# A change to a kernel

A Trainium2 kernel in raw Bass. Each change is traced through the code before it is run; then its result is given, and at the end why.

## The inputs

From the reference program:

~~~python
D_MODEL = 2048
BATCH = 1
SEQ = 256
DEPTH = 1
DEC_BATCH = 8
DEC_SEQ = 1
PAST_LEN = 2048
PAGE_SIZE = 128
GLA_HEADS = 4
GLA_DK = (D_MODEL // 2) // GLA_HEADS
GLA_DV = D_MODEL // GLA_HEADS
GLA_RANK = 16
GLA_TAU = 16
GLA_CHUNK = 64
CONV_DIM = D_MODEL
CONV_WIDTH = 3
PEER_HEADS = 8
N_KEYS = 128
N_EXPERTS = N_KEYS * N_KEYS
PEER_TOPK = 16
DQ_HALF = 128
PEER_BLOCK = 128
EPS = 1e-6
W_IN_WIDTHS = (GLA_HEADS * GLA_DK, GLA_HEADS * GLA_DK, GLA_HEADS * GLA_DV, GLA_HEADS * GLA_DV,
               GLA_RANK, CONV_DIM, CONV_DIM, CONV_DIM, D_MODEL, D_MODEL)
D_IN = sum(W_IN_WIDTHS)
kernel_name = "gla_shortconv_peer_hybrid_step"
_drawn_inputs = setup_inputs
def setup_inputs(seed: int = 0) -> dict:
    key = jax.random.key(seed)
    ks = jax.random.split(key, 20)
    nrm = jax.random.normal
    f32 = jnp.float32
    return {
        "x_prompt": nrm(ks[0], (BATCH, SEQ, D_MODEL), f32),
        "x_sample": nrm(ks[1], (DEC_BATCH, DEC_SEQ, D_MODEL), f32),
        "state_gla": 0.5 * nrm(ks[2], (DEPTH, DEC_BATCH, GLA_HEADS, GLA_DK, GLA_DV), f32),
        "state_conv": nrm(ks[3], (DEPTH, DEC_BATCH, CONV_WIDTH - 1, CONV_DIM), f32),
        "norm1_g": 1.0 + 0.02 * nrm(ks[4], (DEPTH, D_MODEL), f32),
        "w_in": nrm(ks[5], (DEPTH, D_MODEL, D_IN), f32) * D_MODEL ** -0.5,
        "w_alpha_up": nrm(ks[6], (DEPTH, GLA_RANK, GLA_HEADS * GLA_DK), f32) * GLA_RANK ** -0.5,
        "b_alpha": 1.0 + 0.1 * nrm(ks[7], (DEPTH, GLA_HEADS * GLA_DK), f32),
        "gla_norm_g": 1.0 + 0.02 * nrm(ks[8], (DEPTH, GLA_HEADS * GLA_DV), f32),
        "conv_w": nrm(ks[9], (DEPTH, CONV_WIDTH, CONV_DIM), f32) * CONV_WIDTH ** -0.5,
        "conv_b": 0.02 * nrm(ks[10], (DEPTH, CONV_DIM), f32),
        "w_out": nrm(ks[11], (DEPTH, D_MODEL, D_MODEL), f32) * D_MODEL ** -0.5,
        "norm2_g": 1.0 + 0.02 * nrm(ks[12], (DEPTH, D_MODEL), f32),
        "w_query": nrm(ks[13], (DEPTH, D_MODEL, PEER_HEADS * 2 * DQ_HALF), f32) * D_MODEL ** -0.5,
        "sub_keys": nrm(ks[14], (DEPTH, 2, N_KEYS, DQ_HALF), f32) * DQ_HALF ** -0.5,
        "expert_u": nrm(ks[15], (DEPTH, N_EXPERTS, D_MODEL), f32) * D_MODEL ** -0.5,
        "expert_v": 0.1 * nrm(ks[16], (DEPTH, N_EXPERTS, D_MODEL), f32),
        "norm_f_g": 1.0 + 0.02 * nrm(ks[17], (D_MODEL,), f32),
    }
def setup_inputs(seed=0):
    import zlib
    import numpy as np
    out = dict(_drawn_inputs(seed))
    spreads = {}
    factors = {'gla_norm_g': 8.0, 'conv_b': 5.646, 'norm2_g': 8.0, 'norm_f_g': 2.823}
    for name, (base, spread) in spreads.items():
        noise = np.random.default_rng([zlib.crc32(name.encode()), seed]).standard_normal(out[name].shape)
        drawn = base * np.exp(spread * noise) if base else spread * noise
        out[name] = __import__('jax').numpy.asarray(drawn.astype(out[name].dtype))
    for name, factor in factors.items():
        out[name] = (out[name] * factor).astype(out[name].dtype)
    return out
~~~

## The kernel

This version passes the check below. Parts that the changes do not touch are left out, as marked.

~~~python
from contextlib import ExitStack
import concourse.bass as bass
from concourse import mybir
F32 = mybir.dt.float32
F32R = mybir.dt.float32r
U32 = mybir.dt.uint32
ALU = mybir.AluOpType
ACT = mybir.ActivationFunctionType
AX_X = mybir.AxisListType.X
P = 128
EPS = 1e-6
CHUNK = 128
TAU = 16.0
ONE = 1
NEG_BIG = -3.0e38
def hybrid_step(nc, x_prompt, x_sample, state_gla, state_conv, norm1_g, w_in, w_alpha_up, b_alpha,
                gla_norm_g, conv_w, conv_b, w_out, norm2_g, w_query, sub_keys, expert_u, expert_v,
                norm_f_g, y_prompt, y_sample, gla_prompt, conv_prompt, gla_sample, conv_sample):
    D = x_prompt.shape[2]
    TP, TS = x_prompt.shape[1], x_sample.shape[0]
    T = TP + TS
    KT = D // P
    H, DK, DV = state_gla.shape[2:]
    KD = DK // P
    HV = DV // P
    RANK = w_alpha_up.shape[1]
    NKEY = sub_keys.shape[2]
    PH, TOPK = 8, 16
    assert T == 2 * P + TS and KD == 2 and HV == 4 and TS * TOPK == P and NKEY == P
    COL_K = H * DK
    COL_V = 2 * H * DK
    COL_R = COL_V + H * DV
    COL_ALR = COL_R + H * DV
    COL_CB = COL_ALR + RANK
    COL_CC, COL_CX, COL_GA, COL_GB = (COL_CB + D * j for j in (1, 2, 3, 4))
    SIX = (COL_R, COL_GA, COL_CB, COL_CC, COL_CX, COL_GB)
    B_Q, B_K, B_V, B_SIX = 1, 1 + H * KD, 1 + 2 * H * KD, 1 + 2 * H * KD + KT
    SIX_PER_HEAD = 2 * 6 * 2
    B_OUT = B_SIX + H * SIX_PER_HEAD
    B_QRY = B_OUT + KT
    B_END = B_QRY + 2 * PH
    N_PAR = 5 * H + 3
    N_CONSTS, N_LATE_CONSTS = 22, 12
    N_LINKS = 17
    POSTS = 2 * 4 * 2
    def posts(n0):
        n = min(max(n0 + 1 - B_V, 0), KT)
        for b in range(min(max(n0 + 1 - B_SIX, 0), H * SIX_PER_HEAD)):
            n += (b // 2) % 6 not in (2, 3)
        return n + max(n0 + 1 - B_OUT, 0)
# ... lines 51 to 54 left out
    wqry = w_query.rearrange("o (k p) n -> p (o k) n", p=P)
# ... lines 56 to 60 left out
    with ExitStack() as ctx:
        top = (nc.sbuf_base + 63) // 64 * 64
        where = [top]
        def sb_at(name, shape, dt, at):
            return nc.alloc_sbuf_tensor_at(name, shape, dt, offset=at)
        def room(nbytes):
            at = where[0]
            where[0] += (nbytes + 31) // 32 * 32
            assert where[0] <= nc.sbuf_usable_end, (where[0], nc.sbuf_usable_end)
            return at
        def size(shape):
            n = 4
            for s in shape[1:]:
                n *= s
            return n
        def sb(name, shape, dt=F32):
            return sb_at(name, shape, dt, room(size(shape)))
        def sem(name):
            return ctx.enter_context(nc.semaphore(name))
# ... lines 80 to 93 left out
        at_act = where[0]
        act_hi = sb("act_hi", [P, KT, T], F32R)
        act_lo = sb("act_lo", [P, KT, T], F32R)
        at_raw = where[0]
        raw = [sb(f"raw{s}", [P, KT, P]) for s in range(4)]
        at_w = where[0]
        w_hi = [sb(f"w_hi{s}", [P, KT, P], F32R) for s in range(2)]
        w_lo = [sb(f"w_lo{s}", [P, KT, P], F32R) for s in range(2)]
        at_qk = room(4 * KT * T)
# ... lines 103 to 116 left out
        S = sb("S", [P, KD, DV])
# ... lines 118 to 126 left out
        N_S = 8
# ... lines 128 to 147 left out
        bank = [ctx.enter_context(nc.psum_tensor(f"bank{b}", [P, 512], F32)) for b in range(8)]
        ACC, MISC, OB, KV0, KV1, OS = 0, 2, 3, 4, 5, 6
# ... lines 150 to 153 left out
        h2T = sb("h2T", [P, KT, T])
# ... lines 155 to 177 left out
        own_s = sb("own_s", [P, 2, PH])
        N_BLK = 2 * PH
        idx_all = sb("idx_all", [P, N_BLK * TOPK], U32)
        g_all = sb("g_all", [P, N_BLK * TOPK])
        w_all = sb("w_all", [P, N_BLK * TOPK])
        idx_s = sb("idx_s", [P, PH], U32)
        g_s = sb("g_s", [P, PH])
        w_s = sb("w_s", [P, PH])
        N_DIAG = 8
        diag = [sb(f"diag{s}", [P, P]) for s in range(N_DIAG)]
        diag_s = [sb(f"diag_s{s}", [P, TS]) for s in range(PH)]
        RING = 8
        ring_at = [at_act + s * size([P, D]) for s in range(4)] + [at_w + s * size([P, D]) for s in range(4)]
        ring = [sb_at(f"ring{s}", [P, D], F32, at) for s, at in enumerate(ring_at)]
        g_row = sb("g_row", [P, D])
        xslot = [sb_at(f"xslot{s}", [P, KT, P], F32, at_qk + s * size([P, D])) for s in range(3)]
        xs_rep = sb_at("xs_rep", [P, D], F32, at_h2T)
        gf_row = sb_at("gf_row", [P, D], F32, at_h2T + size([P, D]))
        y_tok = x2_tok
        S_U, S_V = 10, 12
        ROWS = 3
        QUERIES = {1: (5, 6), 2: (7,)}
        def on_pe(g, s):
            return s % 2 == 0 if g < N_BLK - 1 else s % 3 == 0 and s < 15
        ORDER = (0, 2, 1)
        def sum_bank(t):
            return 0 if t == 1 else 4
        U_, V_, US_, VS_ = "u", "v", "us", "vs"
        turn_of, done_at = {}, {}
        n_by = {"dot": 0, "dve": 0, "pe": 0}
        order_of = []
# ... lines 209 to 211 left out
                    order_of.append((U_, g, s, "dot"))
                if g > 0:
                    order_of.append((V_, g - 1, s, "pe" if on_pe(g - 1, s) else "dve"))
                if g == S_U and s % 2:
                    order_of.append((US_, 0, s // 2, "dot"))
                if g == S_V and s % 2:
                    order_of.append((VS_, 0, s // 2, "pe"))
        for n, (kind, g, s, who) in enumerate(order_of):
            n_by[who] += 1
            turn_of[kind, g, s] = n
            done_at[n] = (who, n_by[who])
        diag_free = [done_at[n][1] for n, (kind, _, _, who) in enumerate(order_of) if kind == V_ and who == "pe"]
        def ring_slot(kind, g, s):
            return turn_of[kind, g, s] % RING
        def landed(kind, g, s):
            return 16 * (turn_of[kind, g, s] // RING + 1)
        def eaten(kind, g, s):
            return done_at[turn_of[kind, g, s]][1]
        v_dram = nc.dram_tensor("v_samples", [TS, D], F32, kind="Internal").ap()
        consts = sem("consts")
        x_in = [sem(f"x_in{t}") for t in range(3)]
        par_in = sem("par_in")
        conv_in = sem("conv_in")
        keys_in = sem("keys_in")
        wau_in = sem("wau_in")
        par_T = sem("par_T")
        par_ready = sem("par_ready")
        raw_in = [sem(f"raw_in{s}") for s in range(4)]
        hi_done = sem("hi_done")
        lo_done = sem("lo_done")
        mm_done = sem("mm_done")
        acc_read = sem("acc_read")
# ... lines 244 to 291 left out
        soft_e = sem("soft_e")
        spread_mm = sem("spread_mm")
        retrieved = sem("retrieved")
        row_in = sem("row_in")
        h2_ready = sem("h2_ready")
        rep_mm = sem("rep_mm")
        rep_ready = sem("rep_ready")
        ring_in = [sem(f"ring_in{s}") for s in range(RING)]
        u_used = sem("u_used")
        pe_used = sem("pe_used")
        dve_used = sem("dve_used")
        q_s_ready = sem("q_s_ready")
        xslot_in = [sem(f"xslot_in{s}") for s in range(3)]
        h2_turned = sem("h2_turned")
        h2T_ready = sem("h2T_ready")
        sc_mm = sem("sc_mm")
        sc_ready = sem("sc_ready")
        rstd_ready = sem("rstd_ready")
        pick_ready = sem("pick_ready")
        wide_ready = sem("wide_ready")
        s_scores = sem("s_scores")
        s_picked = sem("s_picked")
        gelu_done = sem("gelu_done")
        w_ready = sem("w_ready")
        ws_gelu = sem("ws_gelu")
# ... lines 317 to 330 left out
        def m_at(k):
            return k // 4 * 2 + k % 4 // 2 * (KT // 2) + k % 2
        M = KD * TS
        S_BLOCK = [1 + 5 * (m // 4) + m % 4 for m in range(M)]
        OS_BLOCK = [5 * b + 5 for b in range(M // 4)]
        def s_pair(m):
            return 2 * (m % 4) + m // 8, m // 4 % 2
        def kv_at(m):
            return v_row[m % 4] if s_pair(m)[1] else kv_even
        def raw_slot(n0):
            return n0 % 4, n0 // 4 + 1
        def raw_loads(n0, i, L):
            return 16 * raw_slot(n0)[1] + i * (16 * (L // 4))
        Q_SLOTS = ("x0", "x1", "x2", "r1", "r2", "r3", "r0", "x1", "x2", "r1", "r2", "r3", "r0", "x1", "x2", "r1")
        Q_NTH = [Q_SLOTS[:j].count(Q_SLOTS[j]) for j in range(2 * PH)]
        Q_LAST = [max((z for z in range(j) if Q_SLOTS[z] == Q_SLOTS[j]), default=None) for j in range(2 * PH)]
        def last_raw(s):
            return B_QRY - 1 - (B_QRY - 1 - s) % 4
        def q_buf(j):
            s = int(Q_SLOTS[j][1])
            return raw[s] if Q_SLOTS[j][0] == "r" else xslot[s]
        def q_landed(j):
            s = int(Q_SLOTS[j][1])
            if Q_SLOTS[j][0] == "r":
                return raw_in[s], 16 * (last_raw(s) // 4 + Q_NTH[j] + 2)
            return xslot_in[s], 16 * (Q_NTH[j] + 1)
        @block.sync
        def _(sp):
            for counter in from_one:
                sp.sem_inc(counter, ONE)
            for t in range(2):
                sp.dma_start(x_tok[:, t, :], x_p[:, t, :]).then_inc(x_in[t], 16)
            sp.dma_start(x_tok[0:TS, 2, :], x_s).then_inc(x_in[2], 16)
            n_par = 0
            for h in range(H):
                r = 20 * h
                span = slice(h * DV, (h + 1) * DV)
                for src in (gla_norm_g[:, span], conv_w[0, 0:1, span], conv_w[0, 1:2, span],
                            conv_w[0, 2:3, span], conv_b[:, span]):
                    sp.dma_start(prow[r:r + HV, :], src.rearrange("o (r c) -> (o r) c", c=P)).then_inc(par_in, 16)
                    r += HV
                    n_par += 1
            for r, src in ((80, norm1_g), (80 + KT, norm2_g), (80 + 2 * KT, b_alpha)):
                rows = src.shape[1] // P
                sp.dma_start(prow[r:r + rows, :], src.rearrange("o (r c) -> (o r) c", c=P)).then_inc(par_in, 16)
                n_par += 1
            assert n_par == N_PAR
            sp.dma_start(crow[0:2 * TS, :], state_conv.rearrange("o j s d -> (o j s) d")).then_inc(conv_in, 16)
            sp.dma_start(krow[:], sub_keys.rearrange("o s n d -> n (o s) d")).then_inc(keys_in, 16)
            sp.dma_start(wau[0:RANK, :], w_alpha_up.rearrange("o r n -> (o r) n")).then_inc(wau_in, 16)
            sp.dma_start(conv_sample.rearrange("o j s d -> (o j) s d")[:, 0, :],
                         state_conv.rearrange("o j s d -> (o j) s d")[:, 1, :]).then_inc(conv_copy, 16)
            def load(n0, src, i=0, L=0):
                s = raw_slot(n0)[0]
                if n0 >= 4:
                    sp.wait_ge(lo_done, n0 - 3 + i * L)
                sp.dma_start(raw[s][:], src).then_inc(raw_in[s], 16)
            load(0, win[:, :, COL_ALR:COL_ALR + P])
            for n in (1, 2, 3):
# ... lines 390 to 394 left out
            with sp.Fori(0, H) as i:
                for b in range(SIX_PER_HEAD):
                    cg, t, half = b // 12, (b // 2) % 6, b % 2
                    load(B_SIX + b, win[:, :, bass.ds(SIX[t] + (2 * cg + half) * P + i * DV, P)], i, 24)
            for j in range(KT):
                if j == 4:
                    sp.wait_ge(mm_done, B_OUT + 1)
                load(B_OUT + j, wout[:, :, j * P:(j + 1) * P])
            sp.wait_ge(cleared, 1)
            sp.wait_ge(x2_in, 32)
            sp.dma_start(g_row[:], norm2_g.partition_broadcast(P).rearrange("p o d -> p (o d)")).then_inc(row_in, 16)
            sp.wait_ge(al_done, 2 * KT)
            for j in range(2 * PH):
                s = int(Q_SLOTS[j][1])
                if Q_LAST[j] is not None:
                    sp.wait_ge(mm_done, B_QRY + Q_LAST[j] + 1)
                elif Q_SLOTS[j][0] == "r":
                    sp.wait_ge(lo_done, last_raw(s) + 1)
                sp.dma_start(q_buf(j)[:], wqry[:, :, j * P:(j + 1) * P]).then_inc(q_landed(j)[0], 16)
            sp.wait_ge(mm_done, B_END)
            sp.dma_start(gf_row[:], norm_f_g.partition_broadcast(P)).then_inc(row_in, 16)
            for nth, t in enumerate(ORDER):
                sp.wait_ge(y_ready, nth + 1)
                out, src = ((y_prompt.rearrange("b (t p) d -> p (b t) d", p=P)[:, t, :], y_tok[:, t, :]) if t < 2
                            else (y_sample.rearrange("b s d -> (b s) d"), y_tok[0:TS, 2, :]))
                sp.dma_start(out, src).then_inc(y_out, 16)
            sp.wait_ge(conv_copy, 16)
            sp.wait_ge(y_out, 48)
        @block.gpsimd
        def _(pool):
            g = nc.gpsimd
            n = 0
            def made(ins):
                nonlocal n
                n += 1
                ins.then_inc(consts, 1)
            def ones_where(out, pattern, base, mult, first=None):
                made(g.memset(out, 0.0))
                pool.wait_ge(consts, n)
                made(g.affine_select(out=out, in_=out, compare_op=ALU.not_equal, fill=1.0, base=base,
                                     pattern=pattern, channel_multiplier=mult))
            ones_where(ident[:], [[-1, P]], 0, 1)
            ones_where(eye8[:], [[1, TS], [-1, TS]], 0, 0)
            made(g.memset(causal[:], 1.0))
            pool.wait_ge(consts, n)
            made(g.affine_select(out=causal[:], in_=causal[:], compare_op=ALU.is_ge, fill=0.0, base=0,
                                 pattern=[[1, P]], channel_multiplier=-1))
            def sample_rows(m, pat, mult, width):
                made(g.memset(m[:], 1.0))
                pool.wait_ge(consts, n)
                made(g.affine_select(out=m[:], in_=m[:], compare_op=ALU.is_ge, fill=0.0, base=0,
                                     pattern=[[pat, width]], channel_multiplier=mult))
                pool.wait_ge(consts, n)
                made(g.affine_select(out=m[:], in_=m[:], compare_op=ALU.is_ge, fill=0.0, base=TOPK - 1,
                                     pattern=[[-pat, width]], channel_multiplier=-mult))
            sample_rows(gather8, -TOPK, 1, TS)
            made(g.memset(own16[:], 0.0))
            for j in range(TS):
                pool.wait_ge(consts, n)
                made(g.affine_select(out=own16[:], in_=own16[:], compare_op=ALU.not_equal, fill=1.0,
                                     base=-TOPK * j, pattern=[[-1, TOPK]], channel_multiplier=1))
            made(g.memset(same_h[:], 1.0))
            pool.wait_ge(consts, n)
            made(g.affine_select(out=same_h[:], in_=same_h[:], compare_op=ALU.is_ge, fill=0.0, base=0,
                                 pattern=[[-TS, PH]], channel_multiplier=1))
            pool.wait_ge(consts, n)
            made(g.affine_select(out=same_h[:], in_=same_h[:], compare_op=ALU.is_ge, fill=0.0, base=TS - 1,
                                 pattern=[[TS, PH]], channel_multiplier=-1))
            made(g.iota(iota16[:], pattern=[[1, TOPK]], base=0, channel_multiplier=0,
                        allow_small_or_imprecise_dtypes=True))
            assert n == N_CONSTS, n
            pool.wait_ge(post_done, ONE + KT)
            g.dma_start(v_dram[:], v_tok[0:TS, 2, :]).then_inc(v_out, 16)
            def load_v(n, x):
                i, r = n // 2, n % 2
                g.dma_start(v_row[x][:], v_dram[2 * x + r:2 * x + r + 1, i * DV:(i + 1) * DV].partition_broadcast(P)
                            .rearrange("p o v -> p (o v)")).then_inc(v_in[x], 16)
            def load_s(n):
                j, k = s_pair(n % M)
                g.dma_start(s_ring[n % N_S][:], st_in[:, n // M, k, j, :]).then_inc(s_in[n % N_S], 16)
            for step in range(N_S):
                load_s(step)
            pool.wait_ge(v_out, 16)
            for x in range(4):
                load_v(0, x)
            for step in range(H * M):
                j, k = s_pair(step % M)
                pool.wait_ge(s_new, ONE + step + 1)
                g.dma_start(st_out[:, step // M, k, j, :], s_ring[step % N_S][:]).then_inc(s_out[step % N_S], 16)
                if k == 1 and step // 8 + 1 < 2 * H:
                    load_v(step // 8 + 1, step % 4)
                if step >= 4 and step + 4 < H * M:
                    old = step - 4
                    pool.wait_ge(s_out[old % N_S], 16 * (old // N_S + 1))
                    pool.wait_ge(os_mm, ONE + old // 4 + 1)
                    load_s(old + N_S)
            for s in range(N_S):
                pool.wait_ge(s_out[s], 16 * (H * M // N_S))
            pool.wait_ge(head_done, ONE + H)
            g.dma_start(x2_tok[:, 0:2, :], x_p).then_inc(x2_in, 16)
            g.dma_start(x2_tok[0:TS, 2, :], x_s).then_inc(x2_in, 16)
            pool.wait_ge(cleared, 1)
            sample_rows(spread, 1, -TOPK, P)
            made(g.memset(same_j[:], 0.0))
            for h in range(PH):
                pool.wait_ge(consts, n)
                made(g.affine_select(out=same_j[:].rearrange("p (j r) -> p j r", j=TS),
                                     in_=same_j[:].rearrange("p (j r) -> p j r", j=TS),
                                     compare_op=ALU.not_equal, fill=1.0, base=-TS * h,
                                     pattern=[[-1, TS], [0, TOPK]], channel_multiplier=1))
            assert n == N_CONSTS + N_LATE_CONSTS, n
            def free_slot(n):
                if n >= RING:
                    who, count = done_at[n - RING]
                    if who == "dot":
                        pool.wait_ge(u_used, count)
                    elif who == "dve":
                        pool.wait_ge(dve_used, count)
                    else:
                        pool.wait_ge(pe_used, count)
            def fetch(table, kind, g_, s, idx):
                n = turn_of[kind, g_, s]
                free_slot(n)
                g.indirect_dma_start(ring[n % RING][:], None, table,
                                     bass.IndirectOffsetOnAxis(ap=idx, axis=0)).then_inc(ring_in[n % RING], 16)
            for b in range(N_BLK + 1):
                if b < N_BLK:
                    pool.wait_ge(retrieved, b + 1)
                if b == S_U:
                    pool.wait_ge(s_picked, 1)
                for s in range(TOPK):
                    if b < N_BLK:
                        fetch(eu, U_, b, s, idx_all[:, b * TOPK + s:b * TOPK + s + 1])
                    if b > 0:
                        fetch(ev, V_, b - 1, s, idx_all[:, (b - 1) * TOPK + s:(b - 1) * TOPK + s + 1])
                    if b == S_U and s % 2:
                        fetch(eu, US_, 0, s // 2, idx_s[:, s // 2:s // 2 + 1])
# ... lines 532 to 534 left out
        def _(act):
            a = nc.scalar
            def hi(n0, i=0, L=0):
                if n0 == B_OUT:
                    act.sem_inc(hi_done, 1)
                    return
                s = raw_slot(n0)[0]
                act.wait_ge(raw_in[s], raw_loads(n0, i, L))
                a.activation(w_hi[n0 % 2][:], raw[s][:], ACT.Copy).then_inc(hi_done, 1)
            def evac_wait(n0, i, L):
                act.wait_ge(post_done, ONE + posts(n0 - 4) + i * (POSTS if L == 24 else L if n0 >= B_V else 0))
            def norm():
                for t in range(3):
                    q = P if t < 2 else TS
                    if t:
                        act.wait_ge(ss_done, t)
                    act.wait_ge(x_in[t], 16)
                    a.activation(sq_junk[0:q, :], x_tok[0:q, t, :], ACT.Square,
                                 accum_out=ssq[0:q, t:t + 1]).then_inc(ss_done, 1)
                act.wait_ge(ms_done, 1)
                a.activation(root[:], mean_sq[:], ACT.Sqrt).then_inc(rt_done, 1)
            def act_parts(p, gcol):
                for k in range(KT):
                    act.wait_ge(tr_done, KT * p + k + 1)
                    a.activation(act_hi[:, k, :], bank[2 + k % 6][:, 0:T], ACT.Copy,
                                 scale=pcol[:, gcol + k:gcol + k + 1]).then_inc(ah_done, 1)
# ... lines 561 to 571 left out
            hi(1)
            act.wait_ge(mm_done, 1)
            hi(2)
            a.activation(alr[0:RANK, :], bank[ACC][0:RANK, 0:T], ACT.Copy).then_inc(acc_read, 1)
            def log_decay(step):
                if step == 0:
                    act.wait_ge(la_ev, H * KD)
                    a.activation(la_tmp[:], la[:], ACT.Abs).then_inc(la_step, 1)
                if step == 1:
                    act.wait_ge(la_step, 1)
                    a.activation(la_tmp[:], la_tmp[:], ACT.Exp, scale=-1.0).then_inc(la_step, 1)
                if step == 2:
                    act.wait_ge(la_step, 2)
                    a.activation(la_tmp[:], la_tmp[:], ACT.Ln, bias=1.0).then_inc(la_step, 1)
            def qkv_block(n0, i, L, out):
                act.wait_ge(mm_done, n0 + 1 + i * L)
                if n0 + 2 < B_QRY:
                    hi(n0 + 2, i, L)
                evac_wait(n0, i, L)
                a.activation(out, bank[ACC + n0 % 2][:, 0:T], ACT.Copy).then_inc(acc_read, 1)
            for b in range(4):
                qkv_block(B_Q + b, 0, 0, qk[:, b, :])
# ... lines 594 to 604 left out
            def chunk_exps(i, c):
                act.wait_ge(decayed, ONE + i * 2 + c)
                act.wait_ge(o_mm, ONE + i * 2 + c)
                bt = la[:, i * KD:(i + 1) * KD, c * P:(c + 1) * P]
                for k in range(KD):
                    for out, sc, col in ((dq, 1, 0), (dk, -1, 2), (dk1, -1, 4)):
                        a.activation(out[:, k, :], bt[:, k, :], ACT.Exp, scale=sc / TAU,
                                     bias=cols[:, i * KD + k, col + c:col + c + 1]).then_inc(exps, 1)
                a.activation(dq0[:], bt, ACT.Exp, scale=1.0 / TAU).then_inc(exps, 1)
            def out_norm(i, c):
                src = bank[OB] if c < 2 else bank[OS]
                if c < 2:
                    act.wait_ge(o_mm, ONE + i * 2 + c + 1)
                else:
                    act.wait_ge(os_mm, ONE + 4 * i + 4)
                act.wait_ge(o_tr, ONE + i * 3 + c)
                a.activation(o_sb[:], src[:], ACT.Square, accum_out=gss[:, c:c + 1]).then_inc(o_sum, 1)
            def out_scale(i, c):
                src = bank[OB] if c < 2 else bank[OS]
                act.wait_ge(o_mean, i * 3 + c + 1)
                a.activation(gss[:, 3:4], gss[:, 3:4], ACT.Sqrt).then_inc(o_root, 1)
                act.wait_ge(o_rstd, i * 3 + c + 1)
                a.activation(o_sb[:], src[:], ACT.Copy, scale=gss[:, 4:5]).then_inc(o_ready, 1)
            def out_turned(i, c):
                act.wait_ge(o_tr, ONE + i * 3 + c + 1)
                if c == 0:
                    act.wait_ge(head_done, ONE + i)
                if c < 2:
                    a.activation(oT[:, :, c * P:(c + 1) * P], bank[KV1][:].rearrange("p (b t) -> p b t", b=HV),
                                 ACT.Copy).then_inc(oT_ready, 1)
                else:
                    a.activation(oT[:, :, TP:T].rearrange("p b (g r) -> p b g r", r=2),
                                 bank[OB][:].rearrange("p (b g x) -> p b g x", b=HV, x=32)[:, :, :, 0:2],
                                 ACT.Copy).then_inc(oT_ready, 1)
# ... lines 639 to 694 left out
            def h2_part(k):
                act.wait_ge(h2_turned, k + 1)
                a.activation(h2T[:, k, :], bank[4 + k % 4][:, 0:T], ACT.Copy,
                             scale=pcol[:, 80 + KT + k:81 + KT + k]).then_inc(h2T_ready, 1)
            def squares(nth, t):
                act.wait_ge(ss_done, nth)
                q = P if t < 2 else TS
                a.activation(x2_junk[0:q, :], x2_tok[0:q, t, :], ACT.Square,
                             accum_out=ssq[0:q, t:t + 1]).then_inc(ss_done, 1)
# ... lines 704 to 725 left out
            def query_out(n0):
                half, h = (n0 - B_QRY) % 2, (n0 - B_QRY) // 2
                act.wait_ge(mm_done, n0 + 1)
                src = bank[ACC + n0 % 2]
                a.activation(q_s[:, half, h, :], src[:, TP:T], ACT.Copy).then_inc(q_s_ready, 1)
                a.activation(stage[n0 % 2][:, 0:TP], src[:, 0:TP], ACT.Copy).then_inc(acc_read, 1)
            def scores_out(n0):
                half, h = (n0 - B_QRY) % 2, (n0 - B_QRY) // 2
                act.wait_ge(sc_mm, n0 - B_QRY + 1)
                a.activation(sc[:, :, h, half, :], bank[MISC + n0 % 2][:, 0:2 * P].rearrange("p (t c) -> p t c", t=2),
                             ACT.Copy).then_inc(sc_ready, 1)
            def query_head(h):
                n0 = B_QRY + 2 * h
                query_out(n0)
                query_out(n0 + 1)
                scores_out(n0)
                scores_out(n0 + 1)
            def soft_exp(nth, rows, scale):
                act.wait_ge(soft_in, nth + 1)
                a.activation(soft[0:rows, :], soft[0:rows, :], ACT.Exp, scale=scale).then_inc(soft_e, 1)
            def y_norm(t):
                q, nth = P if t < 2 else TS, ORDER.index(t)
                act.wait_ge(y_sum, 4 * nth + 4)
                if nth:
                    act.wait_ge(y_ss, nth)
                a.activation(xn_tok[0:q, t % 2, :], y_tok[0:q, t, :], ACT.Square,
                             accum_out=ssq[0:q, t:t + 1]).then_inc(y_ss, 1)
                act.wait_ge(y_mean, nth + 1)
                a.activation(root[0:q, t:t + 1], mean_sq[0:q, t:t + 1], ACT.Sqrt).then_inc(y_root, 1)
# ... lines 755 to 803 left out
        def _(dve):
            v = nc.vector
            count = [0]
            def lo(n0, i=0, L=0):
                if n0 == B_OUT:
                    dve.sem_inc(lo_done, 1)
                    return
                s = raw_slot(n0)[0]
                dve.wait_ge(hi_done, n0 + 1 + i * L)
                v.tensor_tensor(w_lo[n0 % 2][:], raw[s][:], w_hi[n0 % 2][:].bitcast(F32),
                                ALU.subtract).then_inc(lo_done, 1)
            def norm(p, src, out):
                dve.wait_ge(ss_done, 3 * p + 3)
                v.tensor_scalar(mean_sq[:], ssq[:], 1.0 / D, EPS, ALU.mult, ALU.add).then_inc(ms_done, 1)
                dve.wait_ge(rt_done, p + 1)
                v.reciprocal(rstd[:], root[:]).then_inc(rs_done, 1)
                dve.wait_ge(rs_done, p + 1)
                for t in range(3):
                    q = P if t < 2 else TS
                    v.tensor_scalar(out[0:q, t, :], src[0:q, t, :], rstd[0:q, t:t + 1], None,
                                    ALU.mult).then_inc(xn_done, 1)
            def act_parts(p, gcol):
                for k in range(KT):
                    dve.wait_ge(ah_done, (2 * p) * KT + k + 1)
                    v.scalar_tensor_tensor(out=act_lo[:, k, :], in0=bank[2 + k % 6][:, 0:T],
                                           scalar=pcol[:, gcol + k:gcol + k + 1],
                                           in1=act_hi[:, k, :].bitcast(F32),
                                           op0=ALU.mult, op1=ALU.subtract).then_inc(al_done, 1)
# ... lines 832 to 871 left out
            def v_copy(n0, i, L):
                dve.wait_ge(v_tr, n0 - B_V + 1 + i * L)
                col = bass.ds((n0 - B_V) * P + i * (L * P), P) if L else slice((n0 - B_V) * P, (n0 - B_V + 1) * P)
                src = bank[MISC + n0 % 2]
                v.tensor_copy(v_tok[:, 0:2, col], src[:, 0:2 * P].rearrange("p (t c) -> p t c", t=2))
                v.tensor_copy(v_tok[0:TS, 2, col], src[0:TS, 2 * P:3 * P]).then_inc(post_done, 1)
# ... lines 878 to 963 left out
                def link(ins):
                    links[0] += 1
                    ins.then_inc(chain, 1)
                    dve.wait_ge(chain, i * N_LINKS + base + links[0])
# ... lines 968 to 985 left out
            def x_add(n0, i, L):
                if n0 == B_OUT:
                    dve.wait_ge(x2_in, 32)
                dve.wait_ge(v_tr, KT + n0 - B_OUT + 1 + i * L)
                col = slice((n0 - B_OUT) * P, (n0 - B_OUT + 1) * P)
                src = bank[MISC + n0 % 2]
                v.tensor_tensor(x2_tok[:, 0:2, col], src[:, 0:2 * P].rearrange("p (t c) -> p t c", t=2),
                                x2_tok[:, 0:2, col], ALU.add)
                v.tensor_tensor(x2_tok[0:TS, 2, col], src[0:TS, 2 * P:3 * P], x2_tok[0:TS, 2, col],
                                ALU.add).then_inc(post_done, 1)
# ... lines 996 to 1009 left out
            def chained(ins):
                links[0] += 1
                ins.then_inc(chain, 1)
                dve.wait_ge(chain, links[0])
            def top8(work, turn):
                eight = slice(8 * turn, 8 * turn + 8)
                for src, vals, at in work:
                    ins = v.max(vals[:, eight], src)
                chained(ins)
                for src, vals, at in work:
                    ins = v.max_index(at[:, eight], vals[:, eight], src)
                chained(ins)
                if turn == 0:
                    for src, vals, at in work:
                        ins = v.match_replace(src, vals[:, eight], src, NEG_BIG)
                    chained(ins)
            def best_keys(src, r):
                work = [(src[r, s, :], val[r, s, :], key_u[r, s, :]) for s in range(2)]
                top8(work, 0)
                top8(work, 1)
            def best_pairs(r, rows):
                chained(v.tensor_tensor(cand[r, :].rearrange("p (a b) -> p a b", a=TOPK),
                                        val[r, 0, :].unsqueeze(2).broadcast_to([rows, TOPK, TOPK]),
                                        val[r, 1, :].unsqueeze(1).broadcast_to([rows, TOPK, TOPK]), ALU.add))
                work = [(cand[r, :], best[r, :], pos[r, :])]
                top8(work, 0)
                top8(work, 1)
                v.tensor_tensor(soft[r, :], best[r, :], best[r, 0:1].broadcast_to([rows, TOPK]),
                                ALU.subtract).then_inc(soft_in, 1)
# ... lines 1039 to 1058 left out
            def soft_norm(nth, r):
                dve.wait_ge(soft_e, nth + 1)
                chained(v.tensor_reduce(soft_s[r, :], soft[r, :], AX_X, ALU.add))
                chained(v.reciprocal(soft_r[r, :], soft_s[r, :]))
            every = slice(0, P)
            def keys_of(b):
                dve.wait_ge(sc_ready, 2 * (b % PH) + 2)
                best_keys(sc[:, b // PH, b % PH], every)
            def pairs_of(b):
                best_pairs(every, P)
            def experts_of(b):
                blk = slice(b * TOPK, (b + 1) * TOPK)
                pick(every, P)
                v.scalar_tensor_tensor(out=idx_all[:, blk], in0=key_sel[:, 0, :], scalar=float(NKEY),
                                       in1=key_sel[:, 1, :], op0=ALU.mult, op1=ALU.add)
                soft_norm(b if b < 9 else b + 1, every)
                v.tensor_scalar(g_all[:, blk], soft[:], soft_r[:], None, ALU.mult).then_inc(retrieved, 1)
            def dot(b, s):
                k = ring_slot(U_, b, s)
                dve.wait_ge(ring_in[k], landed(U_, b, s))
                v.tensor_tensor_reduce(ring[k][:], ring[k][:], xn_tok[:, b // PH, :], 1.0, 0.0, ALU.mult,
                                       ALU.add, w_all[:, b * TOPK + s:b * TOPK + s + 1]).then_inc(u_used, 1)
            def dot_s(s):
                k = ring_slot(US_, 0, s)
                if s == 0:
                    dve.wait_ge(rep_ready, 4)
                dve.wait_ge(ring_in[k], landed(US_, 0, s))
                v.tensor_tensor_reduce(ring[k][:], ring[k][:], xs_rep[:], 1.0, 0.0, ALU.mult, ALU.add,
                                       w_s[:, s:s + 1]).then_inc(u_used, 1)
            def weigh(b, s):
                k, t = ring_slot(V_, b, s), b // PH
                dve.wait_ge(ring_in[k], landed(V_, b, s))
                if eaten(V_, b, s) > 1:
                    dve.wait_ge(dve_used, eaten(V_, b, s) - 1)
                v.scalar_tensor_tensor(out=y_tok[:, t, :], in0=ring[k][:], scalar=w_all[:, b * TOPK + s:b * TOPK + s + 1],
                                       in1=y_tok[:, t, :], op0=ALU.mult, op1=ALU.add).then_inc(dve_used, 1)
            def weights_of(b):
                blk = slice(b * TOPK, (b + 1) * TOPK)
                dve.wait_ge(gelu_done, b + 1)
                v.tensor_tensor(w_all[:, blk], w_all[:, blk], g_all[:, blk], ALU.mult).then_inc(w_ready, 1)
                dve.wait_ge(w_ready, b + 1)
            def row_tile(t):
                q = P if t < 2 else TS
                v.scalar_tensor_tensor(out=xn_tok[0:q, t, :], in0=x2_tok[0:q, t, :], scalar=rstd[0:q, t:t + 1],
                                       in1=g_row[0:q, :], op0=ALU.mult, op1=ALU.mult).then_inc(h2_ready, 1)
            def y_add(t):
                q, nth = P if t < 2 else TS, ORDER.index(t)
                dve.wait_ge(sum_ready, nth + 1)
                if t < 2:
                    dve.wait_ge(dve_used, max(eaten(V_, t * PH + PH - 1, s) for s in range(TOPK) if not on_pe(t * PH + PH - 1, s)))
                for j in range(4):
                    part = y_tok[0:q, t, j * 512:(j + 1) * 512]
                    v.tensor_tensor(part, bank[sum_bank(t) + j][0:q, :], part, ALU.add).then_inc(y_sum, 1)
            def y_mean_of(t):
                q, nth = P if t < 2 else TS, ORDER.index(t)
                dve.wait_ge(y_ss, nth + 1)
                v.tensor_scalar(mean_sq[0:q, t:t + 1], ssq[0:q, t:t + 1], 1.0 / D, EPS, ALU.mult,
                                ALU.add).then_inc(y_mean, 1)
            def y_scale(t):
                q, nth = P if t < 2 else TS, ORDER.index(t)
                if t == 0:
                    dve.wait_ge(row_in, 32)
                dve.wait_ge(y_root, nth + 1)
                v.reciprocal(rstd[0:q, t:t + 1], root[0:q, t:t + 1]).then_inc(y_rstd, 1)
                dve.wait_ge(y_rstd, nth + 1)
                v.scalar_tensor_tensor(out=y_tok[0:q, t, :], in0=y_tok[0:q, t, :], scalar=rstd[0:q, t:t + 1],
                                       in1=gf_row[0:q, :], op0=ALU.mult, op1=ALU.mult).then_inc(y_ready, 1)
            R = PH * TS
# ... lines 1127 to 1144 left out
                    ins.then_inc(wide_ready, 1)
            def sample_own():
                dve.wait_ge(spread_mm, 1)
                for m in range(2):
                    ins = v.tensor_tensor(own[:, m], bank[1][:, m * P:(m + 1) * P].rearrange("p (h k) -> p h k", h=PH),
                                          own16[:].unsqueeze(1).broadcast_to([P, PH, TOPK]), ALU.mult)
                chained(ins)
                chained(v.tensor_reduce(own_s[:], own[:], AX_X, ALU.add))
                v.tensor_copy(idx_s[:], own_s[:, 0])
                v.tensor_copy(g_s[:], own_s[:, 1]).then_inc(s_picked, 1)
            v.tensor_copy(pick_j[0:TS], ident[0:TS, 0:TS].unsqueeze(1).broadcast_to([TS, PH, TS])).then_inc(pick_ready, 1)
            dve.wait_ge(row_in, 16)
            dve.wait_ge(mm_done, B_QRY + 1)
            row_tile(0)
            keys_of(0)
            pairs_of(0)
            experts_of(0)
            dve.wait_ge(h2_ready, 1)
            for b in range(N_BLK + 1):
                for s in range(TOPK):
                    if b < N_BLK:
                        dot(b, s)
                    if b > 0:
                        if s == 0:
                            weights_of(b - 1)
                            if b == S_U + 1:
                                dve.wait_ge(ws_gelu, 1)
                                v.tensor_tensor(w_s[:], w_s[:], g_s[:], ALU.mult).then_inc(ws_ready, 1)
                        if not on_pe(b - 1, s):
                            weigh(b - 1, s)
# ... lines 1175 to 1190 left out
                    if b == ROWS and s in (9, 12):
                        if s == 9:
                            dve.wait_ge(mm_done, B_END)
                        row_tile(1 if s == 9 else 2)
                    if b == 7 and s in (9, 11, 13):
# ... lines 1196 to 1210 left out
        def _(pe):
            mm = nc.tensor.matmul
            tr = nc.tensor.transpose
            def turn(p, src):
                for k in range(KT):
# ... lines 1216 to 1218 left out
                    for t in range(3):
                        q = P if t < 2 else TS
                        if k == 0 and t in (0, 2):
                            if p == 0 or t == 2:
                                pe.wait_ge(xn_done, 3 + p)
                            else:
                                pe.wait_ge(post_done, ONE + posts(B_QRY - 1))
                        ins = tr(b[:, t * P:t * P + q], src[t][0:q, t, k * P:(k + 1) * P], ident[0:q, 0:q])
                    ins.then_inc(tr_done, 1)
            def project(n0, i=0, L=0, parts_from=None):
                pe.wait_ge(lo_done, n0 + 1 + i * L)
                if n0:
                    pe.wait_ge(acc_read, ONE + n0 - 1 + i * L)
# ... lines 1232 to 1240 left out
            def to_tokens(n0, i=0, L=0):
                pe.wait_ge(acc_read, ONE + n0 + 1 + i * L)
                pe.wait_ge(post_done, ONE + posts(n0 - 2) + i * L)
                b = bank[MISC + n0 % 2]
                st = stage[n0 % 2]
                for t in range(2):
                    tr(b[:, t * P:(t + 1) * P], st[:, t * P:(t + 1) * P], ident[:])
                mm(b[0:TS, 2 * P:3 * P], st[:, TP:T], ident[:], start=True, stop=True).then_inc(v_tr, 1)
# ... lines 1249 to 1256 left out
            R = 2 * TS
# ... lines 1258 to 1336 left out
            def project_merged():
                pe.wait_ge(raw_in[B_OUT % 4], 16 * raw_slot(B_OUT)[1])
                pe.wait_ge(acc_read, ONE + B_OUT - 1)
                for k in range(KT):
                    if k % (KT // H) == 0:
                        pe.wait_ge(m_ready, 2 * (k // (KT // H) + 1))
                    ins = mm(bank[ACC + B_OUT % 2][:, 0:T], raw[B_OUT % 4][:, k, :], mT[:, m_at(k), :],
                             start=(k == 0), stop=(k == KT - 1))
                ins.then_inc(mm_done, 1)
            def turn_u():
                pe.wait_ge(u_read, H * HV)
                tr(bank[7][0:2 * KT, 0:P], u_last[:, 0:2, :].rearrange("p r q -> p (r q)"), ident[:])
                tr(bank[7][:, P:2 * P], u_last[:, 2:2 + TS, :].rearrange("p j q -> p (j q)"), ident[:]).then_inc(u_tr, 1)
            project_merged()
            turn_u()
            def turn_h2(k):
                pe.wait_ge(post_done, ONE + posts(B_OUT + k))
                if k >= 4:
                    pe.wait_ge(h2T_ready, k - 3)
                b = bank[4 + k % 4]
                for t in range(3):
                    q = P if t < 2 else TS
                    ins = tr(b[:, t * P:t * P + q], x2_tok[0:q, t, k * P:(k + 1) * P], ident[0:q, 0:q])
                ins.then_inc(h2_turned, 1)
            for b in range(1, KT):
                project(B_OUT + b, parts_from=KT if b == 1 else None)
                to_tokens(B_OUT + b - 1)
                if b >= 2:
                    if b == 5:
                        pe.wait_ge(u_read, H * HV + 1)
                    turn_h2(b - 2)
            def query(n0, ks):
                j = n0 - B_QRY
                if 0 in ks:
                    landed_, count = q_landed(j)
                    pe.wait_ge(landed_, count)
                    pe.wait_ge(acc_read, ONE + n0 - 1)
                out, w = bank[ACC + n0 % 2][:, 0:T], q_buf(j)
                for k in ks:
                    if j == 0:
                        pe.wait_ge(h2T_ready, k + 1)
                    ins = mm(out, w[:, k, :], h2T[:, k, :], start=(k == 0), stop=(k == KT - 1))
                if KT - 1 in ks:
                    ins.then_inc(mm_done, 1)
            def scores(n0):
                j = n0 - B_QRY
                pe.wait_ge(acc_read, ONE + n0 + 1)
                if j >= 2:
                    pe.wait_ge(sc_ready, j - 1)
                else:
                    pe.wait_ge(post_done, ONE + posts(n0 - 2))
                b, st = bank[MISC + n0 % 2], stage[n0 % 2]
                for t in range(2):
                    ins = mm(b[:, t * P:(t + 1) * P], st[:, t * P:(t + 1) * P], keysT[:, j % 2, :], start=True, stop=True)
                ins.then_inc(sc_mm, 1)
            def weigh(b, s, nth, first, final):
                k, t = ring_slot(V_, b, s), b // PH
                pe.wait_ge(diag_ready, nth + 1)
                pe.wait_ge(ring_in[k], landed(V_, b, s))
                for j in range(4):
                    ins = mm(bank[sum_bank(t) + j][:], diag[nth % N_DIAG][:], ring[k][:, j * 512:(j + 1) * 512],
                             start=first, stop=final)
                ins.then_inc(pe_used, 1)
            def weigh_s(s):
                k = ring_slot(VS_, 0, s)
                if s == 0:
                    pe.wait_ge(diag_s_ready, PH)
                    pe.wait_ge(y_sum, 4)
                pe.wait_ge(ring_in[k], landed(VS_, 0, s))
                for j in range(4):
                    ins = mm(bank[sum_bank(2) + j][0:TS, :], diag_s[s][:], ring[k][:, j * 512:(j + 1) * 512],
                             start=(s == 0), stop=(s == PH - 1))
                ins.then_inc(pe_used, 1)
# ... lines 1410 to 1424 left out
            R = PH * TS
# ... lines 1426 to 1473 left out
_INS = ["x_prompt", "x_sample", "state_gla", "state_conv", "norm1_g", "w_in", "w_alpha_up", "b_alpha",
        "gla_norm_g", "conv_w", "conv_b", "w_out", "norm2_g", "w_query", "sub_keys", "expert_u", "expert_v",
        "norm_f_g"]
def kernel(**inputs):
# ... lines 1478 to 1482 left out
    for name in _INS:
        x = np.ascontiguousarray(inputs[name])
        arrays[f"in_{name}"] = x
        args.append(nc.dram_tensor(f"in_{name}", x.shape, mybir.dt.from_np(x.dtype), kind="ExternalInput").ap())
    xp, xs, sg, sc = (inputs[n].shape for n in _INS[:4])
    outs = [xp, xs, (sg[0], xp[0], *sg[2:]), (sc[0], xp[0], *sc[2:]), sg, sc]
    for n, shape in enumerate(outs):
        args.append(nc.dram_tensor(f"out_{n}", tuple(shape), F32, kind="ExternalOutput").ap())
# ... lines 1491 to 1494 left out
~~~

## The check

Each version is built for the chip and then run in the instruction-level simulator with its race detector on. The run must end, and the outputs must be finite and agree with the reference within bounds. A version can fail by a data race, a semaphore race, a deadlock, NaN or inf, wrong values, a read of memory that it has not written, or a refusal by the build. The simulator fills memory that was never written with NaN and refuses most reads of bytes that still belong to an earlier tile.

## Change 1, to the kernel above

~~~diff
--- before.py
+++ after.py
@@ -187,10 +187,12 @@
         diag = [sb(f"diag{s}", [P, P]) for s in range(N_DIAG)]
         diag_s = [sb(f"diag_s{s}", [P, TS]) for s in range(PH)]
         RING = 8
-        ring_at = [at_act + s * size([P, D]) for s in range(4)] + [at_w + s * size([P, D]) for s in range(4)]
+        ring_at = [at_act + s * size([P, D]) for s in range(4)] + [at_w + s * size([P, D]) for s in (2, 3, 0, 1)]
         ring = [sb_at(f"ring{s}", [P, D], F32, at) for s, at in enumerate(ring_at)]
         g_row = sb("g_row", [P, D])
-        xslot = [sb_at(f"xslot{s}", [P, KT, P], F32, at_qk + s * size([P, D])) for s in range(3)]
+        two = 2 * size([P, D])
+        wq_at = (at_qk, at_raw + two, at_raw, at_qk + size([P, D]), at_w, at_raw + two, at_raw, at_qk + size([P, D]))
+        wq = [sb_at(f"wq{h}", [P, KT, 2 * P], F32, at) for h, at in enumerate(wq_at)]
         xs_rep = sb_at("xs_rep", [P, D], F32, at_h2T)
         gf_row = sb_at("gf_row", [P, D], F32, at_h2T + size([P, D]))
         y_tok = x2_tok
@@ -221,10 +223,15 @@
             turn_of[kind, g, s] = n
             done_at[n] = (who, n_by[who])
         diag_free = [done_at[n][1] for n, (kind, _, _, who) in enumerate(order_of) if kind == V_ and who == "pe"]
+        FEW = 6
+        slot_of = [n % FEW if n < 3 * FEW else (n - 3 * FEW) % RING for n in range(len(order_of))]
+        before = [max((z for z in range(max(n - 2 * RING, 0), n) if slot_of[z] == slot_of[n]), default=None)
+                  for n in range(len(order_of))]
+        nth_in_slot = [slot_of[:n].count(slot_of[n]) for n in range(len(order_of))]
         def ring_slot(kind, g, s):
-            return turn_of[kind, g, s] % RING
+            return slot_of[turn_of[kind, g, s]]
         def landed(kind, g, s):
-            return 16 * (turn_of[kind, g, s] // RING + 1)
+            return 16 * (nth_in_slot[turn_of[kind, g, s]] + 1)
         def eaten(kind, g, s):
             return done_at[turn_of[kind, g, s]][1]
         v_dram = nc.dram_tensor("v_samples", [TS, D], F32, kind="Internal").ap()
@@ -301,7 +308,7 @@
         pe_used = sem("pe_used")
         dve_used = sem("dve_used")
         q_s_ready = sem("q_s_ready")
-        xslot_in = [sem(f"xslot_in{s}") for s in range(3)]
+        wq_in = [sem(f"wq_in{h}") for h in range(PH)]
         h2_turned = sem("h2_turned")
         h2T_ready = sem("h2T_ready")
         sc_mm = sem("sc_mm")
@@ -341,19 +348,6 @@
             return n0 % 4, n0 // 4 + 1
         def raw_loads(n0, i, L):
             return 16 * raw_slot(n0)[1] + i * (16 * (L // 4))
-        Q_SLOTS = ("x0", "x1", "x2", "r1", "r2", "r3", "r0", "x1", "x2", "r1", "r2", "r3", "r0", "x1", "x2", "r1")
-        Q_NTH = [Q_SLOTS[:j].count(Q_SLOTS[j]) for j in range(2 * PH)]
-        Q_LAST = [max((z for z in range(j) if Q_SLOTS[z] == Q_SLOTS[j]), default=None) for j in range(2 * PH)]
-        def last_raw(s):
-            return B_QRY - 1 - (B_QRY - 1 - s) % 4
-        def q_buf(j):
-            s = int(Q_SLOTS[j][1])
-            return raw[s] if Q_SLOTS[j][0] == "r" else xslot[s]
-        def q_landed(j):
-            s = int(Q_SLOTS[j][1])
-            if Q_SLOTS[j][0] == "r":
-                return raw_in[s], 16 * (last_raw(s) // 4 + Q_NTH[j] + 2)
-            return xslot_in[s], 16 * (Q_NTH[j] + 1)
         @block.sync
         def _(sp):
             for counter in from_one:
@@ -404,13 +398,21 @@
             sp.wait_ge(x2_in, 32)
             sp.dma_start(g_row[:], norm2_g.partition_broadcast(P).rearrange("p o d -> p (o d)")).then_inc(row_in, 16)
             sp.wait_ge(al_done, 2 * KT)
-            for j in range(2 * PH):
-                s = int(Q_SLOTS[j][1])
-                if Q_LAST[j] is not None:
-                    sp.wait_ge(mm_done, B_QRY + Q_LAST[j] + 1)
-                elif Q_SLOTS[j][0] == "r":
-                    sp.wait_ge(lo_done, last_raw(s) + 1)
-                sp.dma_start(q_buf(j)[:], wqry[:, :, j * P:(j + 1) * P]).then_inc(q_landed(j)[0], 16)
+            sp.wait_ge(mm_done, B_OUT + 1)
+            def load_query(h):
+                sp.dma_start(wq[h][:], wqry[:, :, 2 * h * P:2 * (h + 1) * P]).then_inc(wq_in[h], 16)
+            load_query(0)
+            sp.wait_ge(lo_done, B_QRY - 1)
+            load_query(1)
+            sp.wait_ge(lo_done, B_QRY)
+            load_query(2)
+            sp.wait_ge(mm_done, B_QRY)
+            load_query(4)
+            sp.wait_ge(mm_done, B_QRY + 2)
+            load_query(3)
+            for h in (5, 6, 7):
+                sp.wait_ge(mm_done, B_QRY + 2 * (h - 4) + 2)
+                load_query(h)
             sp.wait_ge(mm_done, B_END)
             sp.dma_start(gf_row[:], norm_f_g.partition_broadcast(P)).then_inc(row_in, 16)
             for nth, t in enumerate(ORDER):
@@ -504,8 +506,11 @@
                                      pattern=[[-1, TS], [0, TOPK]], channel_multiplier=1))
             assert n == N_CONSTS + N_LATE_CONSTS, n
             def free_slot(n):
-                if n >= RING:
-                    who, count = done_at[n - RING]
+                if before[n] is None:
+                    if slot_of[n] >= FEW:
+                        pool.wait_ge(mm_done, B_QRY + 10)
+                else:
+                    who, count = done_at[before[n]]
                     if who == "dot":
                         pool.wait_ge(u_used, count)
                     elif who == "dve":
@@ -515,8 +520,8 @@
             def fetch(table, kind, g_, s, idx):
                 n = turn_of[kind, g_, s]
                 free_slot(n)
-                g.indirect_dma_start(ring[n % RING][:], None, table,
-                                     bass.IndirectOffsetOnAxis(ap=idx, axis=0)).then_inc(ring_in[n % RING], 16)
+                g.indirect_dma_start(ring[slot_of[n]][:], None, table,
+                                     bass.IndirectOffsetOnAxis(ap=idx, axis=0)).then_inc(ring_in[slot_of[n]], 16)
             for b in range(N_BLK + 1):
                 if b < N_BLK:
                     pool.wait_ge(retrieved, b + 1)
@@ -1154,11 +1159,11 @@
                 v.tensor_copy(g_s[:], own_s[:, 1]).then_inc(s_picked, 1)
             v.tensor_copy(pick_j[0:TS], ident[0:TS, 0:TS].unsqueeze(1).broadcast_to([TS, PH, TS])).then_inc(pick_ready, 1)
             dve.wait_ge(row_in, 16)
-            dve.wait_ge(mm_done, B_QRY + 1)
-            row_tile(0)
             keys_of(0)
             pairs_of(0)
             experts_of(0)
+            dve.wait_ge(mm_done, B_QRY + 2)
+            row_tile(0)
             dve.wait_ge(h2_ready, 1)
             for b in range(N_BLK + 1):
                 for s in range(TOPK):
@@ -1368,14 +1373,13 @@
             def query(n0, ks):
                 j = n0 - B_QRY
                 if 0 in ks:
-                    landed_, count = q_landed(j)
-                    pe.wait_ge(landed_, count)
+                    pe.wait_ge(wq_in[j // 2], 16)
                     pe.wait_ge(acc_read, ONE + n0 - 1)
-                out, w = bank[ACC + n0 % 2][:, 0:T], q_buf(j)
+                out, w, cols_ = bank[ACC + n0 % 2][:, 0:T], wq[j // 2], slice(j % 2 * P, (j % 2 + 1) * P)
                 for k in ks:
                     if j == 0:
                         pe.wait_ge(h2T_ready, k + 1)
-                    ins = mm(out, w[:, k, :], h2T[:, k, :], start=(k == 0), stop=(k == KT - 1))
+                    ins = mm(out, w[:, k, cols_], h2T[:, k, :], start=(k == 0), stop=(k == KT - 1))
                 if KT - 1 in ks:
                     ins.then_inc(mm_done, 1)
             def scores(n0):
~~~

### Trace

1. The hunks, in order.
   - `ring_at`: slots 4..7 move from `at_w + (0,1,2,3)*8192` to `at_w + (2,3,0,1)*8192`.
   - `xslot` (three 8 KiB buffers) becomes `wq[0..7]`, each `[P, KT, 2*P]`, over qk, raw and w storage.
   - `slot_of`, `before`, `nth_in_slot` replace `n % RING` and `n // RING`.
   - `xslot_in` (3) becomes `wq_in` (8). The `Q_SLOTS` helpers go.
   - The sync queue issues eight pair loads behind new `lo_done` and `mm_done` waits.
   - `free_slot` and `fetch` use the new tables.
   - Vector: `row_tile(0)` moves behind `experts_of(0)`, and its wait rises from `B_QRY + 1` to `B_QRY + 2`.
   - `query` reads `wq[j // 2]` with a column slice.

2. Constants. H=4 and KD=2 give B_V=17, B_SIX=33, B_OUT=33+96=129, B_QRY=145, B_END=161. `size([P, D])` is 8192 bytes and a `wq` is 4*16*256=16384 bytes. `at_raw` has 32768 bytes (raw0..3) and `at_w` has 32768 (w_hi0, w_hi1, w_lo0, w_lo1). The old xslots reached `at_qk`+24576. The highest new qk extent is `at_qk`+8192+16384, the same end. No `room` call is added, so space does not grow.

3. Contents and shapes. `wqry[:, :, 2*h*P:2*(h+1)*P]` is [128,16,256], matching `wq[h]`. For j=0 the slice is 0:128, for j=1 it is 128:256, and for j=15 it is buffer 7, 128:256, or columns 1920:2048 of the weights. These are the old columns `j*P`. Operands stay F32 in SBUF and the output is still one bank of 264 columns. Each load has 128*16 runs of 1 KiB, over 16 engines, far below the 65,535 descriptors per engine in the Trainium skill's DMA page.

4. Is raw storage free when `wq[1]` and `wq[2]` land? `wq[1]` covers raw2 and raw3. Their last blocks are 142 and 143, and `lo` of block 143 brings `lo_done` to 144 = B_QRY-1, the value waited for. `wq[2]` covers raw0 and raw1, whose last blocks are 144 and 141; it waits for 145. `lo` reads raw after `hi_done`, so the scalar read is over too. The exception is `project_merged`, which reads raw[129 % 4] = raw1 directly. It ends at `mm_done` 130, and `sp.wait_ge(mm_done, B_OUT + 1)` covers it.

5. Is `wq[4]` safe on w_hi0 and w_hi1? Its load waits for `mm_done` 145. Block 144 is the last projection, and PE waits on `lo_done` before it, so the vector reads and scalar writes of w_hi precede that value. Whether some scratch buffer in the left-out allocation lines also sits on w_hi is not visible. Before the change these bytes were rewritten only after `retrieved` 1, so the write is now earlier. This remains an open risk, not a finding.

6. Reuse among query buffers.
   - `wq[3]` at `at_qk`+8192 overlaps the upper half of `wq[0]` and waits for B_QRY+2, when j=0 and 1 are done.
   - `wq[5]` over `wq[1]`: wait B_QRY+4, j=2 and 3 done.
   - `wq[6]` over `wq[2]`: wait B_QRY+6.
   - `wq[7]` over `wq[3]`: wait B_QRY+8, j=6 and 7 done.
   Each buffer has its own semaphore with one load, so `wait_ge(wq_in[j // 2], 16)` is full completion and no other transfer can meet it.

7. Can the issue order 0,1,2,4,3,5,6,7 hang the sync queue? Load 4 depends only on projections. Load 3 needs head 0, whose weights are in the first load. Head 3 then needs load 3, and load 7 needs head 3. Every awaited head is older than the load behind it, so there is no cycle.

8. Ring tables by hand. n=0..17 use slots 0..5 three times. n=18..23 use 0..5 with `before` 12..17. n=24 has slot 6 and searches 8..23, finding none; n=25 has slot 7, likewise none. n=26 has slot 0 and `before` 18, n=32 has slot 6 and `before` 24, and the tail runs at distance 8. The 16-turn window always contains the predecessor. For slot 0, n=18 waits for 16*(3+1)=64, its fourth transfer. Slot 6 at n=24 waits for 16.

9. Are first fills safe? Slots 0..3 lie on `act_hi`/`act_lo`, slots 4 and 5 on w_lo0 and w_lo1. The pool waits `retrieved` 1, which follows `keys_of(0)` and `sc_ready` 2. That follows `query_out` of both head 0 blocks and hence `mm_done` 147, past block 144. Slots 6 and 7 lie on `wq[4]`, read by j=8 and 9. Completion of j=9 gives `mm_done` B_QRY+10, exactly `pool.wait_ge(mm_done, B_QRY + 10)`.

10. Can fewer slots or that wait deadlock? Turns 0..15 are dots of block 0. Then 16 is U(1,0), 17 is V(0,0) on PE, 18 is U(1,1), 19 is V(0,1). n=22 needs the dot of 16. n=23 needs V(0,0), whose weights need `gelu_done` 1 from the sixteen dots; no fetch beyond 17 is needed. n=24 needs head 4. `QUERIES` puts heads 5 and 6 at 1 and head 7 at 2, which leaves 0..4 for earlier. The PE main loop is left out, so that placement is inferred. Head 4's own inputs are load 4 and the `acc_read`/`sc_ready` chain by ACT, none of which uses fetch 24. No cycle shows.

11. Consumer order. `done_at` still gives dot, dve and pe counts in `order_of`, and each consumer issues in that order, so `u_used`, `dve_used` and `pe_used` keep their meaning. `fetch`, `ring_slot` and `landed` share one table. `diag_free` is untouched.

12. Does moved `row_tile(0)` hit `wq[0]`? Its output is `xn_tok[:, 0, :]`; the allocation is left out. The old waits (j=0 done for tile 0, `B_END` for tiles 1 and 2) fit `xn_tok` lying over the qk area in 8 KiB tiles. Then tile 0 is the lower half of `wq[0]`, read by both j=0 and j=1, and `dve.wait_ge(mm_done, B_QRY + 2)` closes it. Tiles 1 and 2 also hold `wq[3]` and `wq[7]`, ended by `mm_done` B_END before `row_tile(1)`.

13. Do the crossed vector operations need the row? `best_keys`, `best_pairs` and the index arithmetic read scores and constants. `soft_norm` reads the exponentials. The first reader is `dot(0, 0)`, and `dve.wait_ge(h2_ready, 1)` still stands between, satisfying the Trainium skill's VectorE warning about same-engine read-after-write. `g_row` is covered by `row_in` 16 ahead. `keys_of(0)` lost the preceding `mm_done` wait, but its `sc_ready` 2 implies a later point. An ACT wait on `h2_ready` before the first exponential would be in left-out lines; nothing printed suggests one.

14. Five more semaphores are allocated. The total cannot be formed, but the printed lists look below the 256 on the core, of which some are reserved.

15. Weighing. The riskiest new access is the load of `wq[4]` over w_hi with ring slots 6 and 7 later over it. The `mm_done` waits for B_QRY and B_QRY+10 close both sides as far as printed lines reach. What remains is an unseen alias or PE order. The forecast is a pass.

Verdict before the run: it passes the check (chance of passing: 83 in 100).

### Result

The version passed the check.

## Why change 1 passed

A near version failed with a data race:

~~~text
RaceCondition: Single-core race (core 0)
WRITE(xn_tok_124) without proper synchronization with prior op READ(wq0_182) which is PE instruction #7342, but this WRITE is only synchronized with PE instructions through #7341.
Prior Instruction I-16041 :  PE Matmult wait:S[acc_read]>=146 out=[dt.float32@bank0_set:[[512, 128], [1, 264]]] in=[dt.float32@h2T_126_set:[[4224, 128], [1, 264]], dt.float32@wq0_182_set+128:[[4096, 128], [1, 128]]] start_tensor_calc=True stop_tensor_calc=False tile_size=(128, 128) tile_position=(0, 0) 
[cut]
~~~

From that version to this one:

~~~diff
--- before.py
+++ after.py
@@ -1160,9 +1160,9 @@
             v.tensor_copy(pick_j[0:TS], ident[0:TS, 0:TS].unsqueeze(1).broadcast_to([TS, PH, TS])).then_inc(pick_ready, 1)
             dve.wait_ge(row_in, 16)
-            dve.wait_ge(mm_done, B_QRY + 1)
-            row_tile(0)
             keys_of(0)
             pairs_of(0)
             experts_of(0)
+            dve.wait_ge(mm_done, B_QRY + 2)
+            row_tile(0)
             dve.wait_ge(h2_ready, 1)
             for b in range(N_BLK + 1):
~~~

The most fragile place is the storage shared by `xn_tok` and `wq[0]`. `wq_at` puts `wq[0]` at `at_qk` as `[P, KT, 2*P]`. Its first 8192 bytes therefore hold columns for k = 0..7 of both j = 0 and j = 1. Previously j = 0 alone used that 8 KiB `xslot`, so `dve.wait_ge(mm_done, B_QRY + 1)` was enough for `row_tile(0)`.

In the passing version `dve.wait_ge(mm_done, B_QRY + 2)` stands before `row_tile(0)`. Each query block increments `mm_done` once, on its last matmul, so B_QRY + 2 = 147 means that j = 1 has finished too. `dve.wait_ge(h2_ready, 1)` still stands before the first `dot`.

The near version kept the old `B_QRY + 1` wait, and its run names `WRITE(xn_tok_124)` against `READ(wq0_182)`. The read is PE instruction #7342, with offset `+128`, `start_tensor_calc=True`, bank0 and `S[acc_read]>=146`. That is the k = 0 matmul of j = 1, since `ONE + n0 - 1` is 146 at n0 = 146 and the slice is 128:256. The message says the write is ordered only through #7341, which is likely the last matmul of j = 0.

The rule comes from the code and the message: a compute writer must be ordered behind the last reader on another engine of all the bytes it overwrites.

The trace in hindsight. Step 12 decided it: it found that the lower half of `wq[0]` is "read by both j=0 and j=1" and closed it with the B_QRY + 2 wait. The near version's message confirms the overlap that step 12 had only inferred, because the allocation of `xn_tok` is left out.

Step 15 ranked `wq[4]` as the riskiest access, while the near version broke at `wq[0]`.

Steps 5, 10, 13 and 14 rested partly on left-out lines or guesses: scratch on the `w_hi` storage, the order of PE work, activation waits, and the semaphore total. The pass settles these for the check; it settles nothing about a chip, where nothing was run.

To carry over. When a buffer is widened to hold the data of two consumers over storage that is reused later, recompute every wait that guards an overwrite of those bytes so that it counts the last of the two readers.
